# A change to a kernel

A Trainium2 kernel in raw Bass. Each change is traced through the code before it is run; then its result is given, and at the end why.

## The inputs

From the reference program:

~~~python
D_MODEL = 1024
BATCH = 1
SEQ = 256
DEPTH = 1
HEAD_DIM = 64
ATTN_HEADS = 8
ATTN_WIDTH = ATTN_HEADS * HEAD_DIM
ROPE_DIM = HEAD_DIM // 4
ROPE_THETA = 500000.0
DILATED_PATTERNS = ((128, 1), (512, 4), (2048, 16))
HG_HEADS = 4
HG_EXPAND = 128
HG_VDIM = 128
HG_KDIM = HG_HEADS * HG_EXPAND
HG_WIDTH = HG_HEADS * HG_VDIM
HG_CHUNK = 64
MIX_WIDTH = ATTN_WIDTH + HG_WIDTH
IN_SIZES = (ATTN_WIDTH, ATTN_WIDTH, ATTN_WIDTH, HG_KDIM, HG_KDIM, HG_WIDTH, HG_WIDTH)
IN_COLS = sum(IN_SIZES)
D_FF = 2816
EPS = 1e-6
NEG_INF = -1e30
DEPTH_2 = 2
CHUNK = 64
D_A = D_MODEL // 2
S5_H = 16
S5_G = D_A // S5_H
S5_P = 64
DT_MIN = 1e-3
DT_MAX = 1e-1
D_B = D_MODEL - D_A
POOL_WINDOWS = (2, 4, 8, 16)
POOL_GROUPS = len(POOL_WINDOWS)
POOL_C = D_B // POOL_GROUPS
SB_HEADS = 16
SB_HEAD_DIM = D_MODEL // SB_HEADS
SB_BLOCK = 128
N_EXPERTS = 16
N_EXPERT_GROUPS = 4
EXPERTS_PER_GROUP = N_EXPERTS // N_EXPERT_GROUPS
TOP_K = 2
D_EXPERT = 512
PLE_DIM = 256
LN_EPS = 1e-5
F32 = jnp.float32
def setup_inputs(seed=0):
    out = dict(first_inputs(seed))
    for name, value in second_inputs(seed + 1).items():
        if name != "x":
            out[name + "_2"] = value
    return out
def setup_inputs(seed=0):
    import zlib
    import numpy as np
    out = dict(_drawn_inputs(seed))
    spreads = {}
    factors = {'q_norm': 3.985,
     'k_norm': 4.227,
     's5_lambda_re_2': 64.0,
     's5_b_re_2': 3.438,
     'ffn2_norm': 3.438,
     's5_b_im_2': 6.584,
     's5_c_re_2': 2.778,
     's5_c_im_2': 3.234,
     'ln_ffn_g_2': 2.814,
     'ln_ffn_b_2': 2.954}
    for name, (base, spread) in spreads.items():
        noise = np.random.default_rng([zlib.crc32(name.encode()), seed]).standard_normal(out[name].shape)
        drawn = base * np.exp(spread * noise) if base else spread * noise
        out[name] = jnp.asarray(drawn.astype(out[name].dtype))
    for name, factor in factors.items():
        out[name] = (out[name] * factor).astype(out[name].dtype)
    return out
~~~

## The kernel

This version passes the check below. Parts that the changes do not touch are left out, as marked.

~~~python
from contextlib import ExitStack, nullcontext
import math
import numpy as np
import concourse.bass as bass
from concourse import mybir
from concourse.alu_op_type import AluOpType as ALU
F32 = mybir.dt.float32
I32 = mybir.dt.int32
F32R = mybir.dt.float32r
ACT = mybir.ActivationFunctionType
AX = mybir.AxisListType.X
T = 256
D = 1024
ALPHA = 4 ** 0.25
CAP = 64
RING = 8
SPLIT = 4
EXTRA = 6
SCOLS = 2048
GROUPS = 11
# ... lines 21 to 27 stand in the diff
    at, out = 0, {}
    for name, n in table:
        out[name] = (at, n)
        at += n
    return out, at
class Line:
    def __init__(self, sem):
        self.sem, self.n = sem, 0
class Signal:
# ... lines 37 to 44 left out
    def mark(self, *key, by=1):
        self.line.n += by
        self.value[key] = self.line.n
        return self.line.sem, by
    def at(self, *key):
        return self.line.sem, self.value.get(key, 1)
    def now(self):
        return self.line.sem, self.line.n
# ... lines 53 to 63 left out
def build(nc, a):
    ctx = ExitStack()
    with ctx:
        base = -(-nc.sbuf_base // 512) * 512
        mem = [0]
        def place(name, at, cols, dt=F32):
            return nc.alloc_sbuf_tensor_at(name, [128, cols], dt, offset=base + 4 * at)[:, :]
        def sb(name, cols, dt=F32):
            at = mem[0]
            mem[0] += -(-cols // 16) * 16
            return place(name, at, cols, dt)
        ring = sb("ring", (RING + SPLIT) * SCOLS)
        halves = place("halves", mem[0] - (RING + SPLIT) * SCOLS, (RING + SPLIT) * SCOLS, F32R)
        xs_at = mem[0]
        Xs = sb("Xs", 2048)
        XN = sb("XN", 2048)
        XNr = place("XNr", mem[0] - 2048, 2048, F32R)
# ... lines 81 to 91 left out
        rest = -(-mem[0] // 128) * 128
        rest_cols = (nc.sbuf_usable_end - base) // 4 - rest
        FB = 9728
        HS, HF = place("HS", rest + FB, 1024), place("HF", rest + FB + 1024, 1024)
        HTh, HTl = place("HTh", rest + FB + 2048, 1024, F32R), place("HTl", rest + FB + 3072, 1024, F32R)
        TMP = place("TMP", rest + FB + 4096, 2048)
        n_phase = [0]
        def phase(start=0):
            n_phase[0] += 1
            at, tag = [start], f"p{n_phase[0]}_"
            def carve(cols, dt=F32):
                at[0] += cols
                assert at[0] <= rest_cols, (at, rest_cols)
                return place(f"{tag}{at[0]}", rest + at[0] - cols, cols, dt)
            carve.at = at
            return carve
        banks = [ctx.enter_context(nc.psum_tensor(f"pb{i}", [128, 512], F32)) for i in range(8)]
# ... lines 109 to 114 left out
        def signal(name, on=None):
            return Signal(on or line(name))
        def par(name, lo=0, n=None):
            o, w = po[name]
            return PR[:, o + lo:o + lo + (w - lo if n is None else n)]
# ... lines 120 to 123 left out
        X3 = Xs[:, :].rearrange("p (t d) -> p t d", t=2)
        XN3 = XN[:, :].rearrange("p (t d) -> p t d", t=2)
        XT3 = [x.rearrange("p (k t) -> p k t", k=8) for x in (XTh, XTl)]
        small_at = [0]
        def small(n):
            at = small_at[0]
            small_at[0] += n
            assert small_at[0] <= 704
            return SM[:, at:at + n]
# ... lines 133 to 140 left out
        plan, index, whole = [], {}, set()
# ... lines 142 to 225 left out
        def act_split(e, c, upto):
            for n in range(c.split, min(upto + 1, len(plan))):
                if n not in whole:
                    e.wait_ge(land[home[n]], landed[n])
                    if high_gone[n] >= 0:
                        e.wait_ge(*used.at(high_gone[n]))
                    e.copy(split_of(n)[0], raw_of(n)).then_inc(*high.mark(n))
                c.split = n + 1
        def dve_split(e, c, upto):
            for n in range(c.split, min(upto + 1, len(plan))):
                if n not in whole:
                    h, l = split_of(n)
                    e.wait_ge(*high.at(n))
                    e.tensor_tensor(l, raw_of(n), h.bitcast(F32), ALU.subtract).then_inc(*low.mark(n))
                c.split = n + 1
# ... lines 241 to 266 left out
        turned, xt_high, xt_low, x_new = signal("turned"), signal("xt_high"), signal("xt_low"), signal("x_new")
        def dve_rms(e, c, key, add):
            for t in range(2):
# ... lines 270 to 273 left out
                e.wait_ge(*c.chain.now())
                e.tensor_scalar(r, ss[:, t:t + 1], 1.0 / D, 1e-6, ALU.mult, ALU.add).then_inc(*mean_sq.mark(key, t))
            for t in range(2):
                r = rs[:, t:t + 1]
                e.wait_ge(*root.at(key, t))
                e.reciprocal(r, r).then_inc(*c.chain.mark())
                e.wait_ge(*c.chain.now())
                e.tensor_scalar(XN3[:, t, :], X3[:, t, :], r, None, ALU.mult).then_inc(*xn.mark(key, t))
        def act_root(e, key):
            for t in range(2):
                r = rs[:, t:t + 1]
                e.wait_ge(*mean_sq.at(key, t))
                e.activation(r, r, ACT.Sqrt).then_inc(*root.mark(key, t))
        def pe_turn(e, key, src3, ready, between=None):
            for t in range(2):
                if t and between:
                    between()
                e.wait_ge(*ready(t))
                for kp in range(4):
                    for k in range(2):
                        i = e.transpose(banks[4 + kp][:, k * 256 + t * 128:k * 256 + t * 128 + 128],
                                        src3[:, t, (2 * kp + k) * 128:(2 * kp + k + 1) * 128], ident)
                    if t:
                        i.then_inc(*turned.mark(key, kp))
        def act_xt(e, key, weight):
            for kp in range(4):
                P = banks[4 + kp]
                e.wait_ge(*turned.at(key, kp))
                if weight is None:
                    e.copy(XTh[:, kp * 512:kp * 512 + 512], P[:, :]).then_inc(*xt_high.mark(key, kp, 0))
                else:
                    for k in range(2):
                        i = 2 * kp + k
                        e.activation(XT3[0][:, i, :], P[:, k * 256:k * 256 + 256], ACT.Copy,
                                     scale=weight[:, i:i + 1]).then_inc(*xt_high.mark(key, kp, k))
        def dve_xt(e, key, weight):
            for kp in range(4):
                P = banks[4 + kp]
                if weight is None:
                    f = slice(kp * 512, kp * 512 + 512)
                    e.wait_ge(*xt_high.at(key, kp, 0))
                    e.tensor_tensor(XTl[:, f], P[:, :], XTh[:, f].bitcast(F32), ALU.subtract).then_inc(*xt_low.mark(key, kp))
                else:
                    e.wait_ge(*xt_high.at(key, kp, 1))
                    for k in range(2):
                        i = 2 * kp + k
                        r = e.scalar_tensor_tensor(XT3[1][:, i, :], P[:, k * 256:k * 256 + 256], weight[:, i:i + 1],
                                                   XT3[0][:, i, :].bitcast(F32), ALU.mult, ALU.subtract)
                    r.then_inc(*xt_low.mark(key, kp))
        acc_half = signal("acc_half")
        def dve_add(e, key, t, ready, scale_x, scale_acc, first=0):
# ... lines 325 to 332 left out
            e.wait_ge(*x_new.now())
# ... lines 334 to 346 left out
        def pe_ffn(e, f):
            def up(n):
# ... lines 349 to 352 left out
                for half in range(2):
                    for k in range(8):
                        if n == 0 and half == 0 and k % 2 == 0:
                            e.wait_ge(*xt_low.at(f.key, k // 2))
# ... lines 357 to 395 left out
        def dve_ffn(e, c, f, aside):
            for g in range(f.groups):
                if g in aside:
                    aside[g]()
                for n in (2 * g, 2 * g + 1):
# ... lines 401 to 405 left out
                    e.tensor_tensor(f.hT[1][:, n % f.slots, :], hf, f.hT[0][:, n % f.slots, :].bitcast(F32),
                                    ALU.subtract).then_inc(*f.h_low.mark(f.key, n))
# ... lines 408 to 426 left out
        def pe_proj(e, key, rhs3, P, fresh=None):
            blk, W = weights(e, key, k=8)
            for c in range(2):
                for k in range(8):
                    if fresh and c == 0 and k % 2 == 0:
                        e.wait_ge(*xt_low.at(fresh, k // 2))
# ... lines 433 to 436 left out
        def pe_tok(e, name, b0, b1, fresh=None, between=None):
            for half in range(2):
                blk, W = weights(e, (name, half), k=4)
                for t, b in ((0, b0), (1, b1)):
                    for k in range(4):
                        if fresh and t == 0 and k % 2 == 0:
                            e.wait_ge(*xt_low.at(fresh, 2 * half + k // 2))
# ... lines 444 to 460 left out
        def act_constants(e):
            e.wait_ge(l_par, 16)
            e.copy(rwh[:, 0:128], par("rw"))
            e.activation(rwh[:, 128:240], par("rw", 0, 112), ACT.Copy, scale=0.0).then_inc(*rw_high.mark())
# ... lines 465 to 469 left out
        def dve_constants(e, c):
            e.wait_ge(*rw_high.at())
            e.tensor_tensor(rwl[:, 0:128], par("rw"), rwh[:, 0:128].bitcast(F32), ALU.subtract)
            e.tensor_scalar(rwl[:, 128:240], par("rw", 0, 112), 0.0, None, ALU.mult).then_inc(*rw_low.mark())
            e.tensor_tensor(lm, lbv[:, 0, :], lbv[:, 1, :], ALU.max).then_inc(*c.chain.mark())
            e.wait_ge(*c.chain.now())
            e.tensor_tensor(l0, lbv[:, 0, :], lm, ALU.subtract)
            e.tensor_tensor(l1, lbv[:, 1, :], lm, ALU.subtract).then_inc(*lb_sub.mark())
            e.wait_ge(*lb_exp.at())
            e.tensor_tensor(l1, l0, l1, ALU.add).then_inc(*c.chain.mark())
            e.wait_ge(*c.chain.now())
            e.reciprocal(l1, l1).then_inc(*c.chain.mark())
            e.wait_ge(*c.chain.now())
            e.tensor_tensor(lbs, l0, l1, ALU.mult).then_inc(*c.chain.mark())
            e.wait_ge(*c.chain.now())
# ... lines 485 to 674 left out
        def act_mix(e, c):
# ... lines 676 to 684 left out
            e.activation(E2, G, ACT.Exp, scale=-1.0).then_inc(*g_exp.mark("E2"))
# ... lines 686 to 690 left out
            for i in range(2):
                for half in range(2):
                    act_split(e, c, index[("w_tok", i), half] + SPLIT - 1 + (half == 0))
                for t in range(2):
# ... lines 695 to 698 left out
                    e.activation(hs3[i][:, t, :], hs3[i][:, t, :], ACT.Sqrt).then_inc(*qk_root.mark(i, t))
# ... lines 700 to 703 left out
            def turned_qk(i, scale):
                for gp in range(2):
                    e.wait_ge(*qk_turned.at(i, gp))
                    e.activation(qkT[i][:, gp * 512:gp * 512 + 512], turned_bank(i, gp)[:, :], ACT.Copy,
                                 scale=scale).then_inc(*qkt_kept.mark(i, gp))
# ... lines 709 to 720 left out
            def values(hp):
                e.wait_ge(*att_v.at(2 * hp + 1))
                e.copy(XT3[0][:, hp, :], banks[6 + hp % 2][:, 0:256]).then_inc(*mix_high.mark("pv", hp))
# ... lines 724 to 733 left out
            def roots():
                e.wait_ge(*rec_mean.at())
                e.activation(rss, rss, ACT.Sqrt).then_inc(*rec_root.mark())
            def rec_xt():
                for hp in range(2):
                    e.wait_ge(*rec_turned.at(hp))
                    e.activation(XTh[:, (4 + 2 * hp) * 256:(6 + 2 * hp) * 256], banks[1 - hp][:, :], ACT.Copy,
                                 scale=par("hgn")).then_inc(*mix_high.mark("rec", hp))
# ... lines 742 to 774 left out
        def dve_mix(e, c):
            for g in range(2):
                dve_split(e, c, index["w_hf", g] + SPLIT)
            e.wait_ge(*lb_done.now())
# ... lines 779 to 789 left out
            e.wait_ge(*scan_done.now())
            e.tensor_tensor(Gt16, gl.to_broadcast([128, 16, 64]), G16, ALU.subtract).then_inc(*g_left.mark())
# ... lines 792 to 800 left out
            for i in range(2):
                for half in range(2):
                    dve_split(e, c, index[("w_tok", i), half] + SPLIT - 1 + (half == 0))
                for t in range(2):
                    e.wait_ge(*qk_sq.at(i, t))
                    e.tensor_reduce(hs3[i][:, t, :], q4[i][:, t, :, :], AX, ALU.add).then_inc(*c.chain.mark())
                    e.wait_ge(*c.chain.now())
# ... lines 808 to 810 left out
                    e.reciprocal(hs3[i][:, t, :], hs3[i][:, t, :]).then_inc(*c.chain.mark())
                    e.wait_ge(*c.chain.now())
# ... lines 813 to 824 left out
            def scaled(h):
                p = PB[h % NP]
                e.wait_ge(*att_exp.at(h))
                e.reciprocal(aden[:, 2 * h:2 * h + 2], aden[:, 2 * h:2 * h + 2]).then_inc(*c.chain.mark())
                e.wait_ge(*c.chain.now())
# ... lines 830 to 832 left out
            def values(hp):
                e.wait_ge(*mix_high.at("pv", hp))
                e.tensor_tensor(XT3[1][:, hp, :], banks[6 + hp % 2][:, 0:256], XT3[0][:, hp, :].bitcast(F32),
                                ALU.subtract).then_inc(*mix_low.mark("pv", hp))
# ... lines 837 to 842 left out
            def states(n):
# ... lines 844 to 847 left out
                else:
                    e.wait_ge(*state_n.now())
# ... lines 850 to 856 left out
            def gated():
                e.wait_ge(*rec_root.at())
                e.reciprocal(rss, rss).then_inc(*c.chain.mark())
                e.wait_ge(*c.chain.now())
# ... lines 861 to 866 left out
            def rec_xt():
                for hp in range(2):
                    f = slice((4 + 2 * hp) * 256, (6 + 2 * hp) * 256)
                    e.wait_ge(*mix_high.at("rec", hp))
                    e.scalar_tensor_tensor(XTl[:, f], banks[1 - hp][:, :], par("hgn"), XTh[:, f].bitcast(F32), ALU.mult,
                                           ALU.subtract).then_inc(*mix_low.mark("rec", hp))
# ... lines 873 to 901 left out
        def pool_mix(e, c):
# ... lines 903 to 905 left out
            for i in range(2):
                for t in range(2):
# ... lines 908 to 911 left out
                    e.wait_ge(*c.chain.now())
# ... lines 913 to 920 left out
                    e.wait_ge(*c.chain.now())
                    e.tensor_tensor(x1, R[0], R[1], ALU.subtract)
                    e.tensor_tensor(x2, R[2], R[3], ALU.add).then_inc(*roped.mark(i, t))
                    e.wait_ge(*roped.now())
# ... lines 925 to 942 left out
        def act_tables(e, c):
            e.activation(dt_, par("ldt"), ACT.Exp).then_inc(*s5_dt.mark())
# ... lines 945 to 948 left out
            e.activation(sh, rr, ACT.Sin, scale=0.5).then_inc(*s5_sin.mark())
        def dve_tables(e, c):
            lre, lim = par("lre"), par("lim")
            def then(i):
                i.then_inc(*c.chain.mark())
                e.wait_ge(*c.chain.now())
# ... lines 955 to 965 left out
            e.wait_ge(*s5_cos.now())
# ... lines 967 to 983 left out
        def act_lam(e, step):
# ... lines 985 to 987 left out
            else:
# ... lines 989 to 991 left out
                e.activation(lk_dt, lk_im, ACT.Sin, scale=0.5).then_inc(*k_sin.mark())
        def dve_lam(e, c, step):
            def then(i):
                i.then_inc(*c.chain.mark())
                e.wait_ge(*c.chain.now())
# ... lines 997 to 1011 left out
        def pool_tables(e, c):
            A, B, C, E = (TMP[:, 512 * i:512 * i + 512] for i in range(4))
            def then(i):
                i.then_inc(*c.chain.mark())
                e.wait_ge(*c.chain.now())
# ... lines 1017 to 1187 left out
        def act_ssm(e, c):
# ... lines 1189 to 1206 left out
            for g in range(4):
                if g % 2 == 0:
                    e.wait_ge(*(used.at(index["pool_w"]) if g else pool_mixed.at()))
                e.activation(XT3[0][:, 4 + g, :], banks[g // 2][:, g % 2 * 256:g % 2 * 256 + 256], ACT.Copy,
                             scale=par("ps", g, 1)).then_inc(*pool_high.mark(g))
            e.wait_ge(*rotated.at("all"))
            for q in range(4):
                e.wait_ge(*y_done.at(q))
                e.activation(yg3[:, q, :], y_bank(q), ACT.Gelu_apprx_tanh).then_inc(*y_gelu.mark(q))
                e.wait_ge(*y_gelu.now())
# ... lines 1217 to 1229 left out
        def dve_ssm(e, c):
            def then(i):
                i.then_inc(*c.chain.mark())
                e.wait_ge(*c.chain.now())
            def unit(a_):
# ... lines 1235 to 1242 left out
                e.wait_ge(*rotated.now())
# ... lines 1244 to 1247 left out
                e.wait_ge(*decayed.now())
# ... lines 1249 to 1252 left out
                e.tensor_tensor(s, RP[:, 0:256], RP[:, 256:512], ALU.subtract).then_inc(*state_re.mark(a_))
# ... lines 1254 to 1261 left out
            e.wait_ge(*recent_dve.now())
            e.wait_ge(*recent_act.at(1))
            for q in range(4):
                i = e.scalar_tensor_tensor(KL[:, 0, q, :], ident, par("sd", q, 1), KL[:, 0, q, :], ALU.mult, ALU.add)
            i.then_inc(*recent_dve.mark("skip"))
            unit(1)
            dve_split(e, c, index["pool_w"])
            unit(2)
            for gp in range(2):
                f = slice(gp * 512, gp * 512 + 512)
                e.wait_ge(*win_high.at(gp))
                e.tensor_tensor(yl[:, f], banks[2 + gp][:, :], yh[:, f].bitcast(F32), ALU.subtract).then_inc(*win_low.mark(gp))
            unit(3)
            e.wait_ge(*state_re.now())
            e.wait_ge(*state_im.at(3))
            e.tensor_copy(RW[:, 0:1], RW[:, 0:1]).then_inc(*rotated.mark("all"))
            for g in range(4):
                P = banks[g // 2]
                e.wait_ge(*pool_high.at(g | 1))
                e.scalar_tensor_tensor(XT3[1][:, 4 + g, :], P[:, g % 2 * 256:g % 2 * 256 + 256], par("ps", g, 1),
                                       XT3[0][:, 4 + g, :].bitcast(F32), ALU.mult, ALU.subtract).then_inc(*pool_low.mark(g))
            dve_split(e, c, index["w_glu"])
            for q in range(4):
                e.wait_ge(*y_high.at(q))
                e.tensor_tensor(ygs[1][:, q, :], yg3[:, q, :], ygs[0][:, q, :].bitcast(F32), ALU.subtract).then_inc(*y_low.mark(q))
            dve_split(e, c, index["ab_out", 2])
            for mp in range(2):
# ... lines 1289 to 1292 left out
                e.tensor_tensor(XTl[:, f], sg[:, f], XTh[:, f].bitcast(F32), ALU.subtract).then_inc(*cat_low.mark(mp))
            for n in (index["w_glu"], index["ab_out", 2]):
                dve_split(e, c, n + SPLIT - 1)
        def pool_ssm(e, c):
            e.wait_ge(*used.at(ffns[1].last))
            e.memset(KL, 0.0).then_inc(*recent_zero.mark())
            for a_ in range(4):
# ... lines 1300 to 1304 left out
                e.wait_ge(*c.chain.now())
                e.tensor_tensor(ST[:, a_, 1, :, :], RQ[:, 0:256], RQ[:, 256:512], ALU.add).then_inc(*state_im.mark(a_))
        GB = XN
        bst, mv, rstd = small(24), small(4), small(2)
        st4 = bst.rearrange("p (t h s) -> p t h s", t=2, h=2)
        mv2 = mv.rearrange("p (t s) -> p t s", t=2)
        l_g, l_b = sem("l_g"), sem("l_b")
        variance, deviation = signal("variance"), signal("deviation")
        moe_half, moe_end = ([sem(f"moe_{x}{i}") for i in range(2)] for x in ("half", "end"))
        def act_norm_load(e, i):
            e.dma_start(GB[:, 0:1024], a["ln_g"][i].partition_broadcast(128)).then_inc(l_g, 16)
            e.dma_start(GB[:, 1024:2048], a["ln_b"][i].partition_broadcast(128)).then_inc(l_b, 16)
        def act_norm(e, i, beside=None):
            for t in range(2):
                r = rstd[:, t:t + 1]
                e.wait_ge(*variance.at(i, t))
                e.activation(r, r, ACT.Sqrt).then_inc(*deviation.mark(i, t))
                if t == 0 and beside:
                    beside()
        def dve_norm(e, c, i, add):
            def then(s):
                s.then_inc(*c.chain.mark())
                e.wait_ge(*c.chain.now())
            for t in range(2):
                x, r, m = X3[:, t, :], rstd[:, t:t + 1], mv2[:, t, :]
                src = [X3[:, t, h * 512:h * 512 + 512] for h in range(2)]
                if add:
                    add(t)
                    for h in range(2):
                        s = e.bn_stats(st4[:, t, h, :], src[h])
                else:
                    src = [banks[2 * t + h][:, :] for h in range(2)]
                    if t == 0:
# ... lines 1338 to 1344 stand in the diff
                e.tensor_scalar(r, m[:, 1:2], 1e-5, None, ALU.add).then_inc(*variance.mark(i, t))
                if t == 0:
                    e.wait_ge(l_g, 16 * (i + 1))
                if add:
                    e.scalar_tensor_tensor(x, x, m[:, 0:1], GB[:, 0:1024], ALU.subtract, ALU.mult)
                else:
                    for h in range(2):
                        f = slice(h * 512, h * 512 + 512)
                        e.scalar_tensor_tensor(x[:, f], src[h], m[:, 0:1], GB[:, f], ALU.subtract, ALU.mult)
                e.wait_ge(*deviation.at(i, t))
                then(e.reciprocal(r, r))
                if t == 0:
# ... lines 1357 to 1362 stand in the diff
            for t in range(2):
                mm(e, banks[2 * t + h][:, :], ident, X3[:, t, h * 512:h * 512 + 512], True, False)
        carve = phase()
        SV = carve(2048)
        sqT, skT = [carve(512) for _ in range(2)], [carve(512) for _ in range(2)]
# ... lines 1368 to 1407 left out
        def pe_stick(e):
            pe_tok(e, ("sb_v", 0), 4, 5, "stick")
            pe_tok(e, ("sb_v", 1), 6, 7)
            for g in range(4):
                if g:
                    e.wait_ge(*sb_kept.at(4 * g - 3))
                pe_proj(e, ("sb_q", g), XT3, banks[0])
                pe_proj(e, ("sb_k", g), XT3, banks[1])
# ... lines 1416 to 1440 left out
        def act_stick(e, c):
# ... lines 1442 to 1449 left out
            for v in range(2):
                for half in range(2):
                    act_split(e, c, index[("sb_v", v), half] + SPLIT - 1 + (half == 0))
                for t in range(2):
                    tok_done(e, ("sb_v", v), t)
                    e.copy(SV3[:, t, v * 512:v * 512 + 512], banks[4 + 2 * v + t][:, :]).then_inc(*sv_kept.mark(v, t))
            act_split(e, c, index[("sb_v", 1), 1] + SPLIT)
            for g in range(4):
# ... lines 1458 to 1463 stand in the diff
                    e.wait_ge(*sb_kept.at(h))
                    if h >= 8:
                        e.wait_ge(*sb_sum.at(h - 8))
                    e.activation(LL[h % 8], ZS[h % 12], ACT.Abs).then_inc(*c.chain.mark("abs", h))
                for h in range(4 * g, 4 * g + 4):
                    e.wait_ge(*c.chain.at("abs", h))
                    e.activation(LL[h % 8], LL[h % 8], ACT.Exp, scale=-1.0).then_inc(*sb_exp.mark(h))
                if g >= 1:
                    weigh(g - 1)
                for h in range(4 * g, 4 * g + 4):
                    e.wait_ge(*sb_exp.at(h))
                    e.activation(LL[h % 8], LL[h % 8], ACT.Ln, bias=1.0).then_inc(*sb_log.mark(h))
            values(2)
            weigh(3)
            for g in range(2):
                act_split(e, c, index["sb_out", g] + SPLIT)
            values(3)
            act_split(e, c, index["sb_out", 2] + SPLIT)
        def dve_stick(e, c):
            def values(g):
                for hp in (2 * g, 2 * g + 1):
                    e.wait_ge(*o_high.at(hp))
                    e.tensor_tensor(OT3[1][:, hp, :], values_bank(hp)[:, 0:256], OT3[0][:, hp, :].bitcast(F32),
                                    ALU.subtract).then_inc(*o_low.mark(hp))
            def after(g):
                for h in range(4 * g, 4 * g + 4):
                    z = ZS[h % 12]
                    e.wait_ge(*sb_sum.at(h))
                    e.tensor_tensor(z, z, banks[4 + h % 4][:, 0:384], ALU.subtract).then_inc(*sb_after.mark(h))
            dve_split(e, c, index[("sb_v", 1), 1] + SPLIT)
            for g in range(4):
# ... lines 1495 to 1505 left out
                dve_split(e, c, index["sb_k", g] + SPLIT)
# ... lines 1507 to 1512 left out
            for g in range(2):
                dve_split(e, c, index["sb_out", g] + SPLIT)
# ... lines 1515 to 1528 left out
        sco, sel, rank, mask, gat = (small(32) for _ in range(5))
        gsc, grk = small(8), small(8)
        slot_gate = small(8)
        wsum = small(2)
        lower = con("lower").rearrange("p (i j) -> p i j", i=4)
        places_m, ple = place("places", rest + 2048, 2048, F32R), place("ple", rest + 4096, 2048)
        cmp1, cmp2 = place("cmp1", rest + 6144, 128), place("cmp2", rest + 6272, 128)
        XL = place("x_low", rest + 6400, 2048, F32R)
# ... lines 1537 to 1539 left out
        XG = [place(f"gather{i}", at, 2048) for i, at in enumerate((rest + 8448, rest))]
        gate_parts = place("gate_parts", rest + 15616, 64, F32R).rearrange("p (t n) -> p t n", t=2)
        LGT = place("logits_t", rest + 2048, 256)
# ... lines 1543 to 1567 left out
        def pe_router(e, i):
            e.wait_ge(*rw_low.at())
            e.wait_ge(*ple_kept.at(i))
            for k in range(8):
                if k % 2 == 0:
                    e.wait_ge(*xt_low.at(("moe", i), k // 2))
# ... lines 1574 to 1587 left out
        def dve_router(e, c, i):
            def then(j):
                j.then_inc(*c.chain.mark())
                e.wait_ge(*c.chain.now())
# ... lines 1592 to 1609 left out
            then(e.tensor_tensor(sel3, sc3, par("rb").unsqueeze(1).to_broadcast([128, 2, 16]), ALU.add))
# ... lines 1611 to 1631 left out
        def dve_places(e, c, i):
            def then(j):
                j.then_inc(*c.chain.mark())
                e.wait_ge(*c.chain.now())
# ... lines 1636 to 1689 left out
        def dve_before_moe(e, c, i):
# ... lines 1691 to 1696 left out
            e.wait_ge(*c.chain.now())
            e.tensor_tensor(gate_parts[:, :, 16:32], g3, gate_parts[:, :, 0:16].bitcast(F32),
                            ALU.subtract).then_inc(*gates_parted.mark(i))
            e.wait_ge(*x_copied.at(i))
            e.tensor_tensor(XL, Xs, XNr.bitcast(F32), ALU.subtract).then_inc(*x_low.mark(i))
# ... lines 1702 to 1704 left out
            for b in (0, 1, 3, 2):
# ... lines 1706 to 1709 left out
                e.wait_ge(*ple_mul.now())
# ... lines 1711 to 1716 left out
            e.wait_ge(*c.chain.now())
# ... lines 1718 to 1721 left out
        SG3 = place("spreads", rest + 4096, 2048, F32R).rearrange("p (x t) -> p x t", x=8)
        SL = [place(f"slots_silu{i}", pr_at + po["bre"][0] + 256 * i, 256) for i in range(2)]
        HM = [place(f"slots_h{i}", pr_at + po["bim"][0] + 256 * i, 256) for i in range(2)]
        HT4 = [place(f"slots_ht{i}", rest + 10496 + 512 * i, 512).rearrange("p (c n) -> p c n", c=4) for i in range(2)]
        Y = [[place(f"slots_y{h}{y}", xs_at + 1024 * h + 512 * y, 512, F32R) for y in range(2)] for h in range(2)]
        XG3 = both(XG, lambda x: x.rearrange("p (k n) -> p k n", k=8))
        class Slots:
            def __init__(self, i):
# ... lines 1730 to 1732 left out
                self.turned, self.spread = signal("turned", pe), signal("spread", pe)
# ... lines 1734 to 1742 left out
        def pe_slots(e, s):
# ... lines 1744 to 1761 left out
            def turn(p, n):
# ... lines 1763 to 1769 left out
                j.then_inc(*s.turned.mark(p, n))
# ... lines 1771 to 1790 left out
                        j = mm(e, D[r, :], HT4[p % 2][:, c, r], blk[x][1][:, c, :], c == 0, c == 3)
                        if c == 3:
                            j.then_inc(*used.mark(blk[x][0]))
            def spread(p, h):
                e.wait_ge(*s.y_low.at(p, h))
                for t in range(2):
# ... lines 1797 to 1804 stand in the diff
                e.wait_ge(*ident_done.at())
                e.wait_ge(*ple_added.at(i, 2))
                for q in range(4):
                    if q == 1:
                        e.wait_ge(*gate_kept.at(i))
                    for k in range(2):
# ... lines 1811 to 1850 left out
        def act_slots(e, c, s):
# ... lines 1852 to 1857 left out
            def kept(p, n):
                e.wait_ge(*s.turned.at(p, n))
                e.copy(HT4[p % 2][:, 2 * n:2 * n + 2, :], banks[7][:, 0:256]).then_inc(*s.h_kept.mark(p, n))
            def high(p, h):
# ... lines 1862 to 1866 left out
                e.activation(Y[h][0], down_bank(p, h)[:, :], ACT.Copy, scale=slot_gate[:, p:p + 1]).then_inc(*s.y_high.mark(p, h))
# ... lines 1868 to 1870 left out
            for p in range(9):
# ... lines 1872 to 1880 left out
                if p == 6:
                    e.wait_ge(*s.gathered.at(3, 3))
                    act_norm_load(e, 2 * i + 1)
        def dve_slots(e, c, s):
            i = s.i
            def mul(p, n):
                e.wait_ge(*s.silu.at(p, n))
                if p:
                    e.wait_ge(*s.turned.at(p - 1, n))
# ... lines 1890 to 1893 left out
            def low(p, h):
                e.wait_ge(*s.y_high.at(p, h))
                e.scalar_tensor_tensor(Y[h][1], down_bank(p, h)[:, :], slot_gate[:, p:p + 1], Y[h][0].bitcast(F32), ALU.mult,
                                       ALU.subtract).then_inc(*s.y_low.mark(p, h))
# ... lines 1898 to 1908 left out
        GG, gT = place("dense_gates", rest + 6144, 4096), place("dense_gate_t", rest + 11264, 256)
        HTD = [[place(f"dense_ht{p}{x}", rest + 4096 * p + 1024 * x, 1024).rearrange("p (c t) -> p c t", c=4)
                for x in range(2)] for p in range(2)]
        SD = [place(f"dense_silu{x}", rest + 10240 + 512 * x, 512) for x in range(2)]
        XD = place("dense_x", rest + 2048, 2048)
        XD3 = XD.rearrange("p (k t) -> p k t", k=8)
        class Dense:
            def __init__(self, i):
                self.i, self.key = i, ("moe", i)
                pe, act, dve = line(f"d{i}_pe"), line(f"d{i}_act"), line(f"d{i}_dve")
                self.x_turned, self.turned, self.rows = signal("x_turned", pe), signal("turned", pe), signal("rows", pe)
# ... lines 1920 to 1922 left out
        def pe_dense(e, f):
# ... lines 1924 to 1961 left out
            j.then_inc(*f.turned.mark())
# ... lines 1963 to 1975 left out
            for p in range(9):
                for n in range(2):
                    if p < 8:
                        up(p, n)
                    if p >= 1:
# ... lines 1981 to 1987 stand in the diff
            e.wait_ge(*ple_added.at(f.i, 2))
            for ep in range(8):
                e.wait_ge(*f.rows.at(ep))
                e.copy(GG[:, 512 * ep:512 * ep + 512], banks[4 + (ep + 1) % 4][:, :]).then_inc(*f.gates.mark(ep))
            for p in range(8):
# ... lines 1993 to 2001 left out
        def dve_dense(e, c, f):
            e.wait_ge(*f.turned.at())
# ... lines 2004 to 2008 left out
            for p in range(8):
                for n in range(2):
# ... lines 2011 to 2014 left out
                    e.wait_ge(*f.mul.now())
# ... lines 2016 to 2026 left out
        def sp_program(e):
            for t in range(2):
                e.dma_start(X3[:, t, :], a["x"][:, t, :]).then_inc(l_x[t], 16)
            e.dma_start(CO[:, :], a["consts"]).then_inc(l_con, 16)
            sp_stream(e)
            for t in range(2):
                e.wait_ge(*x_new.at("norm", 3, t))
                e.dma_start(a["out"][:, t, :], X3[:, t, :]).then_inc(l_out, 16)
            e.wait_ge(l_out, 32)
        def pe_program(e, c):
            def idle(n, P=banks[7]):
                for _ in range(n):
                    mm(e, P[:, :], ident, CO[:, 0:512], True, True)
            e.wait_ge(l_con, 16)
            pe_turn(e, "ffn1", XN3, lambda t: xn.at("ffn1", t))
            idle(2, banks[3])
            pe_ffn(e, ffns[0])
            idle(3)
            e.wait_ge(*mean_sq.at("mix", 1))
            idle(2)
            pe_turn(e, "mix", XN3, lambda t: xn.at("mix", t))
            pe_mix(e)
            idle(3)
            e.wait_ge(*mean_sq.at("ffn2", 1))
            idle(2)
            pe_turn(e, "ffn2", XN3, lambda t: xn.at("ffn2", t))
            pe_ffn(e, ffns[1])
            pe_turn(e, "ssm", X3, lambda t: x_new.at("ffn2", t))
# ... lines 2055 to 2061 stand in the diff
                e.wait_ge(*ple_kept.at(i))
                idle(2, banks[3])
                pe_before_moe(e, i)
                short, n = choose(e, i), used.n
                with e.If(short):
                    pe_slots(e, slots[i])
# ... lines 2068 to 2071 left out
        def act_program(e, c):
            act_root(e, "ffn1")
            act_split(e, c, 0)
            e.wait_ge(l_par, 16)
            act_xt(e, "ffn1", par("n1"))
            act_split(e, c, SPLIT - 1)
            act_ffn(e, c, ffns[0], {1: lambda: (act_constants(e), act_tables(e, c))})
            act_root(e, "mix")
            act_split(e, c, ffns[0].last + SPLIT)
            act_xt(e, "mix", par("nm"))
# ... lines 2082 to 2084 left out
            act_split(e, c, index["w_out", 3] + SPLIT)
            act_xt(e, "ffn2", par("n2"))
            e.dma_start(XN[:, 0:1536], a["s5k"]).then_inc(l_k, 16)
            act_ffn(e, c, ffns[1], {1: lambda: act_lam(e, 0), 3: lambda: act_lam(e, 1)})
            act_split(e, c, ffns[1].last + SPLIT)
            e.dma_start(b_lanes, a["s5b"].rearrange("p (c j h) -> p c j h", c=2, j=16)).then_inc(l_sb, 16)
            e.dma_start(PM, a["windows"].rearrange("p (g c t) -> p g c t", g=4, c=2)).then_inc(l_pm, 16)
            act_xt(e, "ssm", None)
# ... lines 2093 to 2100 stand in the diff
                act_split(e, c, index[("ple_gate", i), 0])
                act_xt(e, ("moe", i), None)
                act_before_moe(e, c, i)
                short = choose(e, i)
                with e.If(short):
# ... lines 2106 to 2112 stand in the diff
            dve_rms(e, c, "ffn1", lambda t: e.wait_ge(l_x[t], 16))
            dve_split(e, c, 0)
            dve_xt(e, "ffn1", par("n1"))
            dve_split(e, c, SPLIT - 1)
            dve_ffn(e, c, ffns[0], {1: lambda: (dve_constants(e, c), dve_tables(e, c))})
            dve_rms(e, c, "mix", add("ffn1", "ffn1", ffns[0].last, None, 0.5))
            dve_xt(e, "mix", par("nm"))
            dve_split(e, c, ffns[0].last + SPLIT)
            dve_mix(e, c)
            dve_rms(e, c, "ffn2", add("mix", "w_out", index["w_out", 3], None, 1.0, 2))
            dve_xt(e, "ffn2", par("n2"))
            dve_split(e, c, index["w_out", 3] + SPLIT)
            dve_ffn(e, c, ffns[1], {2: lambda: dve_lam(e, c, 0), 4: lambda: dve_lam(e, c, 1)})
            for t in range(2):
                dve_add(e, "ffn2", t, acc_done("ffn2", ffns[1].last, t), None, 0.5)
            dve_xt(e, "ssm", None)
            dve_split(e, c, ffns[1].last + SPLIT)
# ... lines 2130 to 2136 stand in the diff
                dve_split(e, c, index[("ple_gate", i), 0])
                dve_xt(e, ("moe", i), None)
                dve_before_moe(e, c, i)
                short = choose(e, i)
                with e.If(short):
# ... lines 2142 to 2154 stand in the diff
            for s in lines:
                s.n = 0
            sp(lambda e: sp_program(e))
            pe(lambda e: pe_program(e, Program(chains["pe"])))
            act(lambda e: act_program(e, Program(chains["act"])))
# ... lines 2160 to 2165 left out
def _constants():
# ... lines 2167 to 2174 left out
    def bias(dist):
        n = ((dist >= 0) & (dist <= 128)).astype(int) + ((dist >= 0) & (dist % 4 == 0)) + ((dist >= 0) & (dist % 16 == 0))
        return np.where(n > 0, np.log(np.maximum(n, 1)), -1e30).astype(f)
    c["nbias"] = -np.concatenate([bias(i - j), bias(128 + i - j), bias(i - j)], axis=1)
# ... lines 2179 to 2182 left out
    c["cos"] = np.cos(ang).astype(f).reshape(2, 128, 8).transpose(1, 0, 2).reshape(128, 16)
    c["sin"] = np.sin(ang).astype(f).reshape(2, 128, 8).transpose(1, 0, 2).reshape(128, 16)
    w = np.array([2, 4, 8, 16])[:, None]
    behind = 128 + np.arange(16)[None, None, :] - np.arange(128)[:, None, None]
    c["pcross"] = ((behind < w[None]) / w[None]).astype(f).reshape(128, 64)
    k = np.arange(4)
    c["lower"] = np.broadcast_to((k[None, :] < k[:, None]).astype(f).reshape(1, 16), (128, 16))
    c["iota"] = np.broadcast_to(np.arange(64, dtype=f), (128, 64))
    return np.concatenate([np.asarray(c[n], f).reshape(128, w_) for n, w_ in CONSTS], axis=1)
def _windows():
# ... lines 2193 to 2195 left out
    return (near / count - (t == s)).astype(np.float32).reshape(128, 1024)
def _layout(inp):
    x = {k: np.asarray(v) for k, v in inp.items()}
    def colpart(v, k):
        return v.reshape(k, 128).T
    def cols(w, n):
        K, N = w.shape
        return w.reshape(K // 128, 128, N // n, n).transpose(2, 1, 0, 3).reshape(N // n, 128, K // 128 * n)
    def rows(w, k):
        K, N = w.shape
        return w.reshape(K // 128 // k, k, 128, N).transpose(0, 2, 1, 3).reshape(K // 128 // k, 128, k * N)
    def ffn(w1, w3):
        n = w1.shape[1] // 128
        return np.stack([cols(w, 128).reshape(n, 128, 8, 128) for w in (w1, w3)], axis=3).reshape(n, 128, 2048)
    o = {}
    p = {"n1": colpart(x["ffn1_norm"], 8), "nm": colpart(x["mix_norm"], 8), "n2": colpart(x["ffn2_norm"], 8),
         "lb": x["hg_lb_logits"].reshape(2, 4, 128).transpose(2, 0, 1).reshape(128, 8),
         "hgn": x["hg_out_norm"].reshape(128, 1),
         "qn": np.broadcast_to(x["q_norm"].reshape(1, 64), (128, 64)),
         "kn": np.broadcast_to(x["k_norm"].reshape(1, 64), (128, 64)),
         "lre": x["s5_lambda_re_2"].reshape(16, 128).T, "lim": x["s5_lambda_im_2"].reshape(16, 128).T,
# ... lines 2217 to 2223 stand in the diff
        for g in range(2):
            z[:, g, :, :, g, :] = b[:, :, g].transpose(1, 3, 0, 2)
        p[n] = z.reshape(128, 512)
    o["params"] = np.concatenate([p[n].reshape(128, w) for n, w in PARAMS], axis=1)
    cc = []
    for key in ("s5_c_re_2", "s5_c_im_2"):
        c = x[key].reshape(16, 2, 16, 64)
# ... lines 2231 to 2233 left out
        cc.append(z.reshape(128, 512))
    o["s5c"] = np.concatenate(cc, axis=1)
    bb = []
    for key in ("s5_b_re_2", "s5_b_im_2"):
        b = x[key].reshape(16, 2, 64, 16)
# ... lines 2239 to 2241 left out
        bb.append(z.reshape(128, 512))
    o["s5b"] = np.concatenate(bb, axis=1)
    lam = []
    for v in (x["s5_lambda_re_2"], x["s5_lambda_im_2"], np.repeat(x["s5_log_dt_2"].reshape(16, 2), 64, axis=1)):
        v = v.reshape(4, 4, 1, 128).transpose(1, 2, 0, 3)
        lam.append(np.broadcast_to(v, (4, 32, 4, 128)).reshape(128, 512))
    o["s5k"] = np.concatenate(lam, axis=1)
    o["consts"] = _constants()
    o["x"] = x["x"].reshape(2, 128, 1024).transpose(1, 0, 2)
# ... lines 2251 to 2260 left out
    o["pool_w"] = x["pool_w_2"][0].transpose(1, 0, 2).reshape(128, 512)
# ... lines 2262 to 2265 left out
    o["sb_v"] = np.stack([rows(w[:, s:s + 512], 4) for s in (2048, 2560)])
    o["sb_out"] = rows(x["sb_w_out_2"][0], 2)
    o["ln_g"] = np.stack([x["ln_mix_g_2"], x["ln_ffn_g_2"]], axis=1).reshape(4, 1024)
    o["ln_b"] = np.stack([x["ln_mix_b_2"], x["ln_ffn_b_2"]], axis=1).reshape(4, 1024)
    o["p"] = x["p_2"].reshape(2, 256, 2, 128).transpose(0, 3, 2, 1).reshape(2, 128, 512)
    o["ple_proj"] = np.stack([rows(x["ple_w_proj_2"][i], 2) for i in range(2)])
    o["ple_gate"] = np.stack([rows(x["ple_w_gate_2"][i], 2) for i in range(2)])
    w = np.stack([x["moe_w1_2"], x["moe_w3_2"]]).reshape(2, 2, 16, 2, 4, 128, 2, 256)
    o["moe_w13"] = w.transpose(1, 2, 6, 3, 5, 4, 0, 7).reshape(2, 16, 2, 2, 128, 2048)
    w = x["moe_w2_2"].reshape(2, 16, 4, 128, 2, 512)
    o["moe_w2"] = w.transpose(0, 1, 4, 3, 2, 5).reshape(2, 16, 2, 128, 2048)
    return {k: np.ascontiguousarray(v) for k, v in o.items()}
def kernel(**inputs):
# ... lines 2279 to 2288 left out
    return r.results[0]["out_0"].reshape(1, 256, 1024)
~~~

## The check

Each version is built for the chip and then run in the instruction-level simulator with its race detector on. The run must end, and the outputs must be finite and agree with the reference within bounds. A version can fail by a data race, a semaphore race, a deadlock, NaN or inf, wrong values, a read of memory that it has not written, or a refusal by the build. The simulator fills memory that was never written with NaN and refuses most reads of bytes that still belong to an earlier tile. The race detector takes semaphore waits and drains, with what follows from them, as order. Queue order serves between TensorE's matmuls and transposes, except in the row-tile case below; on another engine it does not order a compute instruction's write after an earlier compute instruction's read, whatever the distance. It also counts as data races, when nothing orders them, two engines on one PSUM bank and 32-partition quadrant, reads included; two matmuls from different row tiles of one tiling mode into one bank and quadrant; and two Pool instructions in which different Q7 cores both read or both write the same 16 partitions, the cores being counted from each operand's start partition. A wait on an engine's compute instruction covers its earlier compute instructions. Most reads of SBUF or PSUM bytes last written under another tensor's name are refused, padding included.

## Change 1, to the kernel above

~~~diff
--- before.py
+++ after.py
@@ -21,7 +21,7 @@
 TWO_PI = 2 * math.pi
 MAGIC = 1.5 * 2.0 ** 23
 PARAMS = [("bre", 512), ("bim", 512), ("n1", 8), ("nm", 8), ("n2", 8), ("lb", 8), ("hgn", 1), ("qn", 64), ("kn", 64), ("lre", 16),
-          ("lim", 16), ("ldt", 16), ("sd", 4), ("ps", 4), ("rb", 16), ("rw", 128)]
+          ("lim", 16), ("ldt", 16), ("sd", 4), ("ps", 4), ("rb", 16), ("rw", 128), ("lg", 8), ("lt", 8)]
 CONSTS = [("ident", 128), ("ones", 128), ("tri", 128), ("strict", 128), ("neg", 128), ("nbias", 384),
           ("hgm", 128), ("seg", 256), ("cos", 16), ("sin", 16), ("pcross", 64), ("lower", 16), ("iota", 64)]
 def offsets(table):
@@ -1338,7 +1338,7 @@
                         e.wait_ge(moe_half[i // 2], 1)
                         for u in range(2):
                             e.bn_stats(st4[:, u, 0, :], banks[2 * u][:, :])
-                        e.wait_ge(moe_end[i // 2], 1)
+                        e.wait_ge(moe_end[i // 2], 2)
                     s = e.bn_stats(st4[:, t, 1, :], src[1])
                 then(s)
                 then(e.bn_aggr(m, st4[:, t, :, :]))
@@ -1357,6 +1357,62 @@
                     e.wait_ge(l_b, 16 * (i + 1))
                 e.scalar_tensor_tensor(x, x, r, GB[:, 1024:2048], ALU.mult, ALU.add).then_inc(*x_new.mark("norm", i, t))
             e.wait_ge(*x_new.now())
+        x_hat, shifted, affine_done = signal("x_hat"), signal("shifted"), signal("affine_done")
+        nm = small(2)
+        hat = [place(f"hat{i}", rest + 8192 + 256 * i, 256) for i in range(2)]
+        def dve_hat(e, c):
+            def then(s):
+                s.then_inc(*c.chain.mark())
+                e.wait_ge(*c.chain.now())
+            e.wait_ge(moe_half[0], 1)
+            for t in range(2):
+                e.bn_stats(st4[:, t, 0, :], banks[2 * t][:, :])
+            for t in range(2):
+                r, m = rstd[:, t:t + 1], mv2[:, t, :]
+                e.wait_ge(moe_end[0], t + 1)
+                then(e.bn_stats(st4[:, t, 1, :], banks[2 * t + 1][:, :]))
+                then(e.bn_aggr(m, st4[:, t, :, :]))
+                e.tensor_scalar(r, m[:, 1:2], 1e-5, None, ALU.add).then_inc(*variance.mark(1, t))
+                e.wait_ge(*deviation.at(1, t))
+                then(e.reciprocal(r, r))
+                e.tensor_scalar(nm[:, t:t + 1], m[:, 0:1], r, -1.0, ALU.mult, ALU.mult).then_inc(*shifted.mark(t))
+        def act_hat(e):
+            for t in range(2):
+                r = rstd[:, t:t + 1]
+                e.wait_ge(*variance.at(1, t))
+                e.activation(r, r, ACT.Sqrt).then_inc(*deviation.mark(1, t))
+                e.wait_ge(*shifted.at(t))
+                for h in range(2):
+                    e.activation(X3[:, t, h * 512:h * 512 + 512], banks[2 * t + h][:, :], ACT.Identity, bias=nm[:, t:t + 1],
+                                 scale=r).then_inc(*x_hat.mark(t, h))
+        def act_xt_affine(e):
+            g, b = par("lg"), par("lt")
+            for i in range(8):
+                P = banks[4 + i // 2][:, i % 2 * 256:i % 2 * 256 + 256]
+                e.wait_ge(*turned.at("stick", i // 2))
+                e.activation(XT3[0][:, i, :], P, ACT.Identity, bias=b[:, i:i + 1],
+                             scale=g[:, i:i + 1]).then_inc(*xt_high.mark("stick", i // 2, i % 2))
+        def dve_xt_affine(e, c):
+            g, b = par("lg"), par("lt")
+            for i in range(8):
+                P = banks[4 + i // 2][:, i % 2 * 256:i % 2 * 256 + 256]
+                y = hat[i % 2]
+                e.wait_ge(*turned.at("stick", i // 2))
+                e.wait_ge(*xt_high.at("stick", i // 2, i % 2))
+                e.tensor_scalar(y, P, g[:, i:i + 1], b[:, i:i + 1], ALU.mult, ALU.add).then_inc(*c.chain.mark())
+                e.wait_ge(*c.chain.now())
+                j = e.tensor_tensor(XT3[1][:, i, :], y, XT3[0][:, i, :].bitcast(F32), ALU.subtract)
+                if i % 2:
+                    j.then_inc(*xt_low.mark("stick", i // 2))
+        def pool_affine(e, c):
+            e.wait_ge(l_g, 32)
+            e.wait_ge(l_b, 32)
+            e.wait_ge(*turned.at("stick", 3))
+            for t in range(2):
+                x = X3[:, t, :]
+                e.tensor_tensor(x, x, GB[:, 0:1024], ALU.mult).then_inc(*c.chain.mark())
+                e.wait_ge(*c.chain.now())
+                e.tensor_tensor(x, x, GB[:, 1024:2048], ALU.add).then_inc(*affine_done.mark(t))
         def normed_x(i):
             return lambda t: x_new.at("norm", i, t)
         def pe_carry(e, h):
@@ -1458,6 +1514,9 @@
                 e.wait_ge(*used.at(index["sb_q", g]))
                 e.activation(sqT[g % 2], banks[0][:, :], ACT.Copy, scale=0.125).then_inc(*sq_kept.mark(g))
                 act_split(e, c, index["sb_k", g] + SPLIT)
+                if g == 2:
+                    e.wait_ge(*affine_done.at(1))
+                    act_norm_load(e, 2)
                 if g >= 2:
                     values(g - 2)
                 for h in range(4 * g, 4 * g + 4):
@@ -1797,8 +1856,11 @@
                     for y in range(2):
                         j = mm(e, banks[2 * t + h][:, :], SG3[:, p, t * 128:t * 128 + 128], Y[h][y], False,
                                p == 7 and y == 1)
+                    if p == 7 and h:
+                        j.then_inc(moe_end[i], 1)
                 if p == 7:
-                    j.then_inc((moe_half, moe_end)[h][i], 1)
+                    if h == 0:
+                        j.then_inc(moe_half[i], 1)
                 else:
                     j.then_inc(*s.spread.mark(p, h))
             def turn_places():
@@ -1981,7 +2043,7 @@
                         down(p - 1, n)
             e.wait_ge(*used.now())
             e.sem_inc(moe_half[i], 1)
-            e.sem_inc(moe_end[i], 1)
+            e.sem_inc(moe_end[i], 2)
         def act_dense(e, c, f):
             e.wait_ge(*f.x_turned.at())
             act_norm_load(e, 2 * f.i + 1)
@@ -2055,7 +2117,8 @@
             pe_ssm(e)
             for i in range(2):
                 if i:
-                    pe_turn(e, "stick", X3, normed_x(1), lambda: idle(2, banks[0]))
+                    idle(2, banks[7])
+                    pe_turn(e, "stick", X3, lambda t: x_hat.at(t, 1))
                     pe_stick(e)
                 pe_ple_proj(e, i)
                 pe_turn(e, ("moe", i), X3, normed_x(2 * i))
@@ -2093,8 +2156,8 @@
             act_ssm(e, c)
             for i in range(2):
                 if i:
-                    act_xt(e, "stick", None)
-                    act_norm_load(e, 2)
+                    act_xt_affine(e)
+                    act_split(e, c, index[("sb_v", 0), 1])
                     act_stick(e, c)
                 act_norm(e, 2 * i)
                 act_ple_proj(e, i)
@@ -2106,7 +2169,11 @@
                     act_slots(e, c, slots[i])
                 with e.Else():
                     act_dense(e, c, dense[i])
-                act_norm(e, 2 * i + 1, None if i else lambda: act_split(e, c, index[("sb_v", 0), 1]))
+                if i:
+                    act_norm(e, 3)
+                else:
+                    act_split(e, c, index[("sb_v", 0), 0])
+                    act_hat(e)
         def dve_program(e, c):
             def add(key, name, last, scale_x, scale_acc, first=0):
                 return lambda t: dve_add(e, key, t, acc_done(name, last, t), scale_x, scale_acc, first)
@@ -2130,7 +2197,8 @@
             dve_ssm(e, c)
             for i in range(2):
                 if i:
-                    dve_xt(e, "stick", None)
+                    dve_xt_affine(e, c)
+                    dve_split(e, c, index[("sb_v", 0), 1])
                     dve_stick(e, c)
                 key, name = ("stick", "sb_out") if i else ("ssm", "ab_out")
                 dve_norm(e, c, 2 * i, add(key, name, index[name, 3], ALPHA, None))
@@ -2142,13 +2210,16 @@
                     dve_slots(e, c, slots[i])
                 with e.Else():
                     dve_dense(e, c, dense[i])
-                dve_norm(e, c, 2 * i + 1, None)
-                if i == 0:
+                if i:
+                    dve_norm(e, c, 3, None)
+                else:
                     dve_split(e, c, index[("sb_v", 0), 0])
+                    dve_hat(e, c)
         def pool_program(e, c):
             pool_mix(e, c)
             pool_tables(e, c)
             pool_ssm(e, c)
+            pool_affine(e, c)
             pool_stick(e, c)
         chains = {name: signal(name + "_chain") for name in ("pe", "act", "dve", "pool")}
         def programs(sp, pe, act, dve, pool):
@@ -2217,7 +2288,8 @@
          "ldt": np.repeat(x["s5_log_dt_2"].reshape(16, 2), 64, axis=1).T,
          "sd": x["s5_d_2"].reshape(4, 128).T, "ps": x["pool_scale_2"].reshape(4, 128).T,
          "rb": np.broadcast_to(x["router_bias_2"].reshape(1, 16), (128, 16)),
-         "rw": x["router_w_2"].reshape(8, 128, 16).transpose(1, 0, 2).reshape(128, 128)}
+         "rw": x["router_w_2"].reshape(8, 128, 16).transpose(1, 0, 2).reshape(128, 128),
+         "lg": colpart(x["ln_ffn_g_2"][0], 8), "lt": colpart(x["ln_ffn_b_2"][0], 8)}
     for n, key in (("bre", "s5_b_re_2"), ("bim", "s5_b_im_2")):
         b = x[key].reshape(4, 4, 2, 64, 16)
         z = np.zeros((4, 2, 16, 4, 2, 64), b.dtype)
~~~

### Trace

1. Hunks in order.
 - PARAMS and `_layout`: 16 more columns, "lg" and "lt", the gain and shift of norm 1 laid out per channel.
 - `dve_norm`: the wait on `moe_end[i // 2]` goes from 1 to 2.
 - New helpers: `nm` (2 columns), `hat` (two 256-column tiles at rest + 8192), `dve_hat`, `act_hat`, `act_xt_affine`, `dve_xt_affine`, `pool_affine`. They touch Xs, XT3, GB, banks 0 to 7, and the signals variance, deviation, shifted, x_hat, xt_high, xt_low, affine_done.
 - `act_stick`: at g == 2, a wait on `affine_done.at(1)`, then `act_norm_load(e, 2)`.
 - `spread`: at p == 7, h == 1, each t increments `moe_end`; h == 0 still increments `moe_half` once.
 - Dense path: `sem_inc(moe_end[i], 2)`.
 - PE program: idle on bank 7 before the turn, which now waits on `x_hat.at(t, 1)`.
 - Act, DVE and Pool programs: calls exchanged and splits moved.

2. `moe_end` values. At p = 7, h = 1, the last matmul of t = 0 (bank 1) gives 1 and that of t = 1 (bank 3) gives 2. For h = 0 only `moe_half` is incremented, after bank 2. The dense path adds 2 at once. `dve_hat` waits for `t + 1`, and norm 3 waits for 2 on index 1. Each threshold is reachable, and all increments come from the PE in order.

3. Does `act_hat` overwrite bytes that the PE still reads? `Y[h][y]` lies at `xs_at + 1024 * h + 512 * y`, so X3[:, 0, :] covers Y[0] and X3[:, 1, :] covers Y[1]. Writing X3[:, 0] follows variance(1, 0), which follows `moe_end` 1. By then `spread(7, 0)`, the last reader of Y[0], is complete, assuming the unprinted call order puts it first, as `moe_half` before `moe_end` suggests. Y[1] is read until t = 1 ends, and X3[:, 1] is written only after `moe_end` 2. This is safe even with the earlier start.

4. Banks 0 to 3 in the new norm. DVE reads banks 0 and 2 after `moe_half`, bank 1 at `moe_end` 1, bank 3 at 2. Act reads banks 0 and 1 after `shifted.at(0)`, which DVE marks after its own reads of both. During Act's t = 0 reads, DVE may read bank 3 only. Act reads banks 2 and 3 after `shifted.at(1)`. No bank is shared at one time.

5. The [P, 1] operands. `then(e.bn_aggr(...))` and `then(e.reciprocal(r, r))` complete before `nm` is formed, and `shifted.mark(t)` covers r and nm for Act. The result is (x - mean) * r, as scale r and bias -mean * r. The arithmetic holds.

6. `idle(2, banks[7])`: could Act or DVE still read bank 7? In the slots path `kept` reads bank 7 to make HT4, which the PE needs for the last down matmuls before `spread(7, ...)`. That PE order closes it for `kept`; for the dense path the up and down banks are in left-out lines.

7. `pool_affine` writes X3 after `turned.at("stick", 3)`. The PE reached that after both x_hat waits, so Act's writes and the PE's reads precede. The multiply and add are separated by `c.chain.now()`. GB's next load follows `affine_done.at(1)`; the following norm reads X3 only behind the sb_out accumulation, which depends on Act work issued after that wait. The `l_g` counts of 32 and then 48 fit.

8. Now `act_xt_affine` beside `dve_xt_affine`, both with `P = banks[4 + i // 2][:, i % 2 * 256:...]`.
 - Act, i = 0: waits turned("stick", 0), reads bank 4 columns 0 to 255, marks xt_high("stick", 0, 0).
 - Act, i = 1: waits the same turned value, already met, reads bank 4 columns 256 to 511, marks xt_high("stick", 0, 1).
 - DVE, i = 0: waits `xt_high.at("stick", i // 2, i % 2)`, which is ("stick", 0, 0), then `e.tensor_scalar(y, P, ...)` reads bank 4 columns 0 to 255.

9. Is anything between DVE's i = 0 read and Act's i = 1 read of bank 4? DVE's wait covers only Act's i = 0. Act's i = 1 waits on no DVE signal. Different columns do not help: the Trainium skill's PSUM page says that ScalarE and VectorE reads of one bank × quadrant collide even at disjoint columns. The tiles span all 128 partitions, so every quadrant is shared.

10. Does the pattern repeat? Middle trip: DVE i = 4 reads bank 6 after Act's i = 4, while Act's i = 5 reads bank 6. Last pair: i = 6 and 7 on bank 7, the same. Odd i is fine, since Act then moves to the next bank. The earlier `dve_xt` had `e.wait_ge(*xt_high.at(key, kp, 1))` before both halves, which put both Act reads of the bank first; the new per-half wait drops exactly that.

11. Remaining places. XT3[1] has xt_low marked at odd i with the keys `pe_tok` waits for. `hat` is reused at i + 2 after the same-engine subtract; DVE i + 1's chain wait lies after that subtract, and a wait on an engine's compute instruction covers its earlier compute instructions. `hat` lies over x_low and the first gather tile, whose PE readers belong to the finished MoE; its relation to the stick tiles is in left-out lines. The count of `small` columns against 704 cannot be formed. Act's split of ("sb_v", 0), 1 comes before the PE needs it, so no cycle is seen.

12. The ordering gap of steps 8 to 10 does not depend on timing for a detector that counts only waits and drains as order between two engines. No build refusal or cycle shows in the printed lines ahead of it. The expected first failure is the unordered Act and DVE reads of bank 4 in the stick transpose evacuation.

Verdict before the run: it fails with a data race (chance of passing: 4 in 100).

### Result

The version failed with a data race.

~~~text
PsumBankConflict: PSUM bank conflict (core 0): DVE READ(pb4) and the earlier Activation READ(pb4) both use PSUM bank 4, partitions 0-31, and nothing orders them: the earlier instruction is Activation instruction #416 and engine DVE is only synchronized with Activation instructions through #415.
Prior Instruction I-12052 : ACT Activation wait:S[turned]>=21 out=[dt.float32r@XTh_54_set+256:[[2048, 128], [1, 256]]] in=[dt.float32@pb4_set+256:[[512, 128], [1, 256]], dt.float32@PR_56_set+1394:[[1401, 128], [1, 1]], dt.float32@PR_56_set+1386:[[1401, 128], [1, 1]], 0] func=ActivationFunctionType.Identity  update:S[xt_high]++1
Current Instruction I-13805 : DVE TensorScalarPtr wait:S[xt_high]>=33 out=[dt.float32@hat0_117_set:[[256, 128], [1, 256]]] in=[dt.float32@pb4_set:[[512, 128], [1, 256]], dt.float32@PR_56_set+1385:[[1401, 128], [1, 1]], dt.float32@PR_56_set+1393:[[1401, 128], [1, 1]]] op0=AluOpType.mult reverse0=False op1=AluOpType.add reverse1=False apply_transpose=False is_tensor_scalar_addr=False is_scalar_tensor_tensor=False is_tensor_tensor_scan=False negate_second_output=False  update:S[dve_chain]++1
~~~

## Trying a fix

Steps 8 to 10 found it. The earlier Activation #416 reads `pb4_set+256`, its i = 1. The current DVE `TensorScalarPtr` reads `pb4_set` for i = 0 under `S[xt_high]>=33`, which reaches only #415. All four banks need the wait on key 1.

~~~diff
--- before.py
+++ after.py
@@ -1399,5 +1399,5 @@
                 y = hat[i % 2]
                 e.wait_ge(*turned.at("stick", i // 2))
-                e.wait_ge(*xt_high.at("stick", i // 2, i % 2))
+                e.wait_ge(*xt_high.at("stick", i // 2, 1))
                 e.tensor_scalar(y, P, g[:, i:i + 1], b[:, i:i + 1], ALU.mult, ALU.add).then_inc(*c.chain.mark())
                 e.wait_ge(*c.chain.now())
~~~

Key 1 is marked by the second Act read of each bank, and that wait covers the first read too, so DVE enters a bank only when Act has left it. Act waits for no DVE mark inside this loop, so no cycle arises. Counts and space stay the same. The remaining risk is a fault the first one hid, in the overlay of `hat`, in the reuse of GB, or in the reordered splits, which rest partly on left-out lines. Chance of passing: 80 in 100.

The patched version passed the check.

The run confirms that the added order clears the reported pair and that no fault behind it shows on the paths run; the patched version was not run on a chip. The patch cures the fault. It gives up the overlap of DVE's even-i read with Act's odd-i read of the same bank, which was the fault itself; DVE's even-i subtract, which follows that read, now comes after Act's odd-i read as well. The forecast's doubts about `hat`, GB and the splits rested partly on left-out lines.

## Why change 1 failed

The deciding rule comes from the PSUM page of the Trainium skill and from the check: two engines on one bank and quadrant must be ordered, reads and disjoint columns included. Before the change, `act_xt(e, "stick", None)` copied each whole bank in one instruction, so the wait on `xt_high.at(key, kp, 0)` covered every Act read of it. A chip can be harmed: the page records `PSUM_COLLISION` and wrong data where ScalarE and VectorE reads overlap in time.

The trace in hindsight. The forecast was right, and steps 8 and 9, which hold, decided it with the very pair of the message. Step 10 finds the repeats but is false on what the change replaced, since it takes the weighted branch of `dve_xt` for the one that the stick call used: "The earlier `dve_xt` had `e.wait_ge(*xt_high.at(key, kp, 1))` before both halves" and "the new per-half wait drops exactly that". The replaced call was `dve_xt(e, "stick", None)`, whose branch waits on `xt_high.at(key, kp, 0)`. The quoted wait protects the weighted calls, such as "ffn1". Steps 3, 6, 7 and 11 leaned partly on left-out lines (the order of `spread`, the dense banks, the stick tiles, the `small` total); the pass of the patched version settles those doubts for the simulator on the paths it ran.

To carry over. When one ScalarE read of a whole PSUM bank is split into several and VectorE reads the same bank, check that every pair of their reads that shares a bank and a quadrant is ordered, one way or the other. Either VectorE's wait covers the last ScalarE read of that bank, not merely the one that produced its own columns, or each later ScalarE read waits for the VectorE reads before it.
